# A change to a kernel

A Trainium2 kernel in raw Bass. Each change is traced through the code before it is run; then its result is given, and at the end why.

## The inputs

From the reference program:

~~~python
D_MODEL = 1024
BATCH = 1
SEQ = 1024
DEPTH = 2
N_MIXERS = 2
PLE_DIM = 256
ROPE_THETA = 10000.0
NORM_EPS = 1e-6
Q_BLOCK = 128
MLA_HEADS = 8
MLA_Q_RANK = 256
MLA_KV_RANK = 256
MLA_NOPE_DIM = 128
MLA_ROPE_DIM = 64
MLA_V_DIM = 128
MLA_WIDTH = MLA_HEADS * MLA_V_DIM
MLA_SPLITS = [MLA_Q_RANK, MLA_Q_RANK + MLA_KV_RANK, MLA_Q_RANK + MLA_KV_RANK + MLA_ROPE_DIM]
MLA_IN = MLA_Q_RANK + MLA_KV_RANK + MLA_ROPE_DIM + MLA_WIDTH
DSA_HEADS = 8
DSA_KV_HEADS = 2
DSA_HEAD_DIM = 128
DSA_WIDTH = DSA_HEADS * DSA_HEAD_DIM
IDX_HEADS = 8
IDX_DIM = 64
TOPK_MAX = 256
DSA_SIZES = [DSA_WIDTH, DSA_KV_HEADS * DSA_HEAD_DIM, DSA_KV_HEADS * DSA_HEAD_DIM,
             IDX_HEADS * IDX_DIM, IDX_DIM, IDX_HEADS, DSA_WIDTH]
DSA_SPLITS = [int(v) for v in np.cumsum(DSA_SIZES)[:-1]]
DSA_IN = int(sum(DSA_SIZES))
N_MLA_LAYERS = (DEPTH + 1) // 2
N_DSA_LAYERS = DEPTH // 2
kernel_name = "hybrid_mla_dsa_gated_ple"
_drawn_inputs = setup_inputs
def setup_inputs(seed: int = 0) -> dict:
    key = jax.random.key(seed)
    ks = jax.random.split(key, 20)
    def w(k, shape, fan_in):
        return jax.random.normal(k, shape, jnp.float32) * (fan_in ** -0.5)
    def gain(k, shape):
        return 1.0 + 0.02 * jax.random.normal(k, shape, jnp.float32)
    x = jax.random.normal(ks[0], (BATCH, SEQ, D_MODEL), jnp.float32)
    p = jax.random.normal(ks[1], (DEPTH, BATCH, SEQ, PLE_DIM), jnp.float32)
    offset = jax.random.randint(ks[2], (BATCH, 1), 0, 1024, dtype=jnp.int32)
    positions = jnp.arange(SEQ, dtype=jnp.int32)[None, :] + offset
    return {
        "x": x,
        "p": p,
        "positions": positions,
        "norm_in": gain(ks[3], (DEPTH, D_MODEL)),
        "mla_w_in": w(ks[4], (N_MLA_LAYERS, D_MODEL, MLA_IN), D_MODEL),
        "mla_q_norm": gain(ks[5], (N_MLA_LAYERS, MLA_Q_RANK)),
        "mla_kv_norm": gain(ks[6], (N_MLA_LAYERS, MLA_KV_RANK)),
        "mla_w_uq": w(ks[7], (N_MLA_LAYERS, MLA_Q_RANK, MLA_HEADS * (MLA_NOPE_DIM + MLA_ROPE_DIM)), MLA_Q_RANK),
        "mla_w_uk": w(ks[8], (N_MLA_LAYERS, MLA_KV_RANK, MLA_HEADS, MLA_NOPE_DIM), MLA_KV_RANK),
        "mla_w_uv": w(ks[9], (N_MLA_LAYERS, MLA_KV_RANK, MLA_HEADS, MLA_V_DIM), MLA_KV_RANK),
        "mla_w_out": w(ks[10], (N_MLA_LAYERS, MLA_WIDTH, D_MODEL), MLA_WIDTH),
        "dsa_w_in": w(ks[11], (N_DSA_LAYERS, D_MODEL, DSA_IN), D_MODEL),
        "dsa_w_out": w(ks[12], (N_DSA_LAYERS, DSA_WIDTH, D_MODEL), DSA_WIDTH),
        "ple_w_proj": w(ks[13], (DEPTH, PLE_DIM, D_MODEL), PLE_DIM),
        "ple_norm": gain(ks[14], (DEPTH, D_MODEL)),
        "ple_w_gate": w(ks[15], (DEPTH, D_MODEL, D_MODEL), D_MODEL),
        "final_norm": gain(ks[16], (D_MODEL,)),
    }
def setup_inputs(seed=0):
    import zlib
    import numpy as np
    out = dict(_drawn_inputs(seed))
    spreads = {}
    factors = {'norm_in': 8.0,
     'mla_q_norm': 8.0,
     'mla_kv_norm': 8.0,
     'ple_norm': 78.048,
     'final_norm': 23.399}
    for name, (base, spread) in spreads.items():
        noise = np.random.default_rng([zlib.crc32(name.encode()), seed]).standard_normal(out[name].shape)
        drawn = base * np.exp(spread * noise) if base else spread * noise
        out[name] = __import__('jax').numpy.asarray(drawn.astype(out[name].dtype))
    for name, factor in factors.items():
        out[name] = (out[name] * factor).astype(out[name].dtype)
    return out
~~~

## The kernel

This version passes the check below. Parts that the changes do not touch are left out, as marked.

~~~python
from contextlib import ExitStack
import numpy as np
import concourse.bass as bass
from concourse import mybir
ALU = mybir.AluOpType
ACT = mybir.ActivationFunctionType
F32 = mybir.dt.float32
F32R = mybir.dt.float32r
U32 = mybir.dt.uint32
I32 = mybir.dt.int32
AX_X = mybir.AxisListType.X
P = 128
S = 1024
D = 1024
T = S // P
KD = D // P
CW = 512
HEADS = 8
RANK = 256
NOPE, ROPE_D = 128, 64
MLA_SCALE = float(np.float32((NOPE + ROPE_D) ** -0.5))
HD = 128
DSA_SCALE = float(np.float32(HD ** -0.5))
KV_HEADS = 2
GROUP = HEADS // KV_HEADS
IDX_HEADS, IDX_DIM = 8, 64
IDX_SCALE = float(IDX_DIM ** -0.5)
W_IDX_SCALE = float(np.float32(IDX_HEADS ** -0.5))
TOPK = 256
FULL = TOPK // P
PLE = 256
EPS = 1e-6
NEG = -3.0e38
HALF = HD // 2
NFREQ = HALF
SCORE_AT = [P * t * (t + 1) // 2 for t in range(T + 1)]
SPREAD = T - FULL
SEARCH = [2, 4, 5, 3, 6, 7]
ACT_TILES = [3, 6, 7]
TWO_PI = 2 * np.pi
RAW_SLOTS = 3
def two_pi_parts():
    c1 = 6.28125
    bits = np.frombuffer(np.float32(TWO_PI - c1).tobytes(), np.uint32)[0] & 0xFFFFF000
    c2 = float(np.frombuffer(np.uint32(bits).tobytes(), np.float32)[0])
    return c1, c2, TWO_PI - c1 - c2
SMALL = 2
SEQ = {
# ... lines 49 to 58 left out
RES = ["ring0", "ring1", "headW"]
CHUNKS = [(lay, i) + c for lay in (0, 1) for i, c in enumerate(SEQ[lay])]
DMA_SEMS = (["raw_ld%d" % i for i in range(RAW_SLOTS)] + ["x_ld%d" % t for t in range(T)] +
            ["const_ld", "gain", "z_st0", "z_st1", "z_ld", "xin0", "xin1", "p_ld0", "p_ld1",
             "x2_st", "st0", "st1", "cs_st", "cs_ld", "t2_ld", "k0_ld", "lat_ld", "pe_st", "pe_ld0", "pe_ld1", "out_st"])
PLAIN_SEMS = ["a_full", "b_full", "hi", "lo", "sq", "rstd", "xn", "w", "zs", "rot_in", "rot",
# ... lines 65 to 68 left out
def plan():
    steps, now = [], {n: 0 for n in DMA_SEMS + PLAIN_SEMS}
    bank_free = {b: [] for b in range(8)}
    ring_at = {"A": 0, "B": 0}
    read_by = {}
    granules = [0]
    def add(kind, incs=None, ring=None, jobs=0, freed=None, wide=False, **kw):
        s = Step()
        s.kind, s.before = kind, dict(now)
        for n, k in (incs or {}).items():
            now[n] += k * (16 if n in DMA_SEMS else 1)
        s.after = dict(now)
        s.n = dict(kw)
        s.banks, s.free = [], []
        for j in range(jobs):
            if wide:
                first = (ring_at[ring] + 1) // 2 * 2 % 4
                ring_at[ring] = first + 2
                first += 4 if ring == "B" else 0
                banks = [first, first + 1]
            else:
                banks = [ring_at[ring] % 4 + (4 if ring == "B" else 0)]
                ring_at[ring] += 1
            need = {}
            for b in banks:
                for n, v in bank_free[b]:
                    need[n] = max(need.get(n, 0), v)
            s.banks.append(banks[0])
            s.free.append(sorted(need.items()))
            for b in banks:
                bank_free[b] = [(n, s.before[n] + j + 1) for n in freed]
        steps.append(s)
        return s
    def w(chunk, d):
        lay, i, name, src, c0, n, buf = chunk
        res = RES[buf]
        g = granules[0]
        granules[0] += 1
        first = (lay, i) == (0, 0)
        done = "w0" if first else "w"
        incs = {done: 1, "raw_ld%d" % (g % RAW_SLOTS): 1}
        if first:
            incs["w_hi"] = 1
        s = add("w_first" if first else "w", incs, src=src, d=d, c0=c0, cols=n, raw_free=raw_free(g),
                buf=buf, g=g, reader=read_by.get(res) if d == 0 else None)
        split_at.append((done, s.after[done]))
        w_after[(lay, i, d)] = split_at[g]
    w_after = {}
    split_at = []
    def raw_free(g):
        return split_at[g - RAW_SLOTS] if g >= RAW_SLOTS else None
    def ahead(chunk, job):
        for d in ([0, 1] if job == 0 else [job + 1] if job + 1 < KD else []):
            w(chunk, d)
    def small_piece(kind, res, k, **kw):
        g = granules[0]
        granules[0] += 1
        s = add(kind, {"w": 1, "raw_ld%d" % (g % RAW_SLOTS): 1}, piece=k, g=g, res=res,
                raw_free=raw_free(g), reader=read_by.get(res) if k == 0 else None, **kw)
        split_at.append(("w", s.after["w"]))
        return s.after["w"]
    def small_w(kind, res, pieces=2, **kw):
        return [small_piece(kind, res, k, **kw) for k in range(pieces)]
    lo_at = {}
    def norm_a(t, slot, ready, gain):
        return add("norm_a", {"sq": 1, "rstd": 1, "xn": 1}, t=t, slot=slot, ready=ready, gain=gain)
    def norm_b(t, slot, xn):
        s = add("norm_b", {"b_full": 2, "hi": 2, "lo": 2}, ring="B", jobs=2, freed=["lo"],
                t=t, slot=slot, xn=xn)
        lo_at[("act", t)] = s.after["lo"]
    def gain(which):
        return add("gain", {"gain": 1}, which=which, reader=read_by.get("G"))
    def split4(src, slot, ready, cols=CW, **kw):
        return add("split4", {"b_full": 1, "hi": 1, "lo": 1}, ring="B", jobs=1, freed=["lo"],
                   src=src, slot=slot, ready=ready, cols=cols, **kw)
    def chunk_of(lay, i):
        return next(c for c in CHUNKS if c[:2] == (lay, i))
    def next_chunk(lay, i):
        at = [c[:2] for c in CHUNKS].index((lay, i)) + 1
        return CHUNKS[at] if at < len(CHUNKS) else None
    def proj(lay, i, job, freed, incs, **kw):
        c = chunk_of(lay, i)
        half = {"z": job // 4, "kpe": job, "kiwi": job}.get(c[2])
        tiles = [job] if half is None else range(4 * half, 4 * half + 4)
        s = add("proj", dict(incs, a_full=1), ring="A", jobs=1, freed=freed, lay=lay, chunk=i, name=c[2], cols=c[5],
                buf=c[6], job=job, half=half, w_ready=[w_after[(lay, i, d)] for d in range(KD)],
                act=max(lo_at[("act", t)] for t in tiles), **kw)
        read_by[RES[c[6]]] = ("a_full", s.after["a_full"])
        return s
    add("load_x", {"x_ld0": 1}, t=0)
    add("start", {"gain": 1, "consts": 1})
    def load_x(t):
        add("load_x", {"x_ld%d" % t: 1}, t=t)
    def z_chunk(lay, i, base, prefetch=True, extra=None):
        for job in range(8):
            if prefetch:
                ahead(next_chunk(lay, i), job)
            slot = job % 2
            proj(lay, i, job, ["zs"], {"zs": 1, "z_st%d" % slot: 1}, slot=slot, base=base)
            if extra:
                extra(8 * (base // CW) + job)
    def rope_job(lay, i, job, slot, extra_inc=None, **kw):
        inc = {"rot_in": 1, "rot": 1}
        inc.update(extra_inc or {})
        return proj(lay, i, job, ["rot"], inc, slot=slot, **kw)
    def key_job(lay, i, job):
        return proj(lay, i, job, ["fk"], {"fk": 1}, slot=job)
    def key_back(lay, job, fk, **kw):
        incs = {"b_full": 1, "rot_in": 1, "rot": 1}
        if lay == 1:
            incs["widx"] = 1
        return add("key_back", incs, ring="B", jobs=1, freed=["rot"], lay=lay, job=job, fk=fk, **kw)
    def key_split(lay, job, rot):
        return split4("p1" if lay == 0 else "t2", job, ("rot", rot), dest="kpeT", j=job).after["lo"]
    normed = {}
    def norm0(t):
        normed[t] = norm_a(t, t % 2, ("x_ld%d" % t, 16), now["gain"]).after["xn"]
    first = chunk_of(0, 0)
    norm0(0)
    for d in range(3):
        w(first, d)
    norm_b(0, 0, normed[0])
    load_x(1)
    w(first, 3)
    w(first, 4)
    w(first, 5)
    norm0(1)
    load_x(2)
    w(first, 6)
    w(first, 7)
    add("small_loads", {"const_ld": 2, "lat_ld": 2})
    norm_b(1, 1, normed[1])
    load_x(3)
    for t in range(T):
        if t + 4 < T:
            load_x(t + 4)
        if t + 2 < T:
            norm0(t + 2)
        w(next_chunk(0, 0), t)
        w(next_chunk(0, 1), t)
        proj(0, 0, t, ["xn"], {"sq": 2, "rstd": 1, "xn": 1}, slot=t % 2)
        if t + 2 < T:
            norm_b(t + 2, t % 2, normed[t + 2])
    latent_rows = now["xn"]
    read_by["G"] = ("xn", now["xn"])
    tb = add("tables", {"stage": 2, "trig": 2, "cs_st": 1})
    fk = [key_job(0, 1, job).after["fk"] for job in range(2)]
    rots = []
    def z0_extra(k):
        if k in (0, 1):
            rots.append(key_back(0, k, fk[k], trig=tb.after["trig"]).after["rot"])
        elif k in (2, 3):
            lo_at["kpeT"] = key_split(0, k - 2, rots[k - 2])
        elif k in (7, 8):
            for t in range(4 * (k - 7), 4 * (k - 6)):
                lo_at["cT"] = lo_at["cT%d" % t] = split4("xr", 0, ("xn", latent_rows), dest="cT", t=t).after["lo"]
        if 8 <= k < 15:
            pe_job(k - 8)
            if k > 8:
                pe_split(k - 9)
            pe_turn(k - 8)
        if k == 14:
            pe_job(7)
            head_w.update(enumerate(small_w("head_w", "headW", pieces=3, h=0)))
        if k == 15:
            pe_split(6)
            pe_turn(7)
    def pe_job(t):
        s = add("pe_proj", {"b_full": 1}, ring="B", jobs=1, freed=["rot"], t=t,
                w_ready=pe_w[-1], c_ready=lo_at["cT%d" % t])
        pe_full[t] = (s.banks[0], s.after["b_full"])
        read_by["headW"] = ("b_full", s.after["b_full"])
    pe_full, pe_rot, head_w = {}, {}, {}
    def pe_turn(t):
        pe_rot[t] = add("pe_turn", {"rot_in": 1, "rot": 1}, t=t, bank=pe_full[t][0], full=pe_full[t][1]).after["rot"]
    def pe_split(t):
        add("pe_split", {"b_full": 2, "hi": 2, "lo": 2, "pe_st": 1}, ring="B", jobs=2, freed=["lo"], t=t,
            rot=pe_rot[t])
    def pe_load(h):
        return add("pe_load", {"pe_ld%d" % (h % 2): 1}, h=h, stored=now["pe_st"],
                   reader=now["a_full"]).after["pe_ld%d" % (h % 2)]
    z_chunk(0, 2, 0, extra=z0_extra)
    pe_w = small_w("pe_w", "headW", pieces=2)
    z_chunk(0, 3, CW, prefetch=False, extra=z0_extra)
    att = {"n": 0}
    order = [6, 7, 0, 1, 4, 5, 2, 3]
    def s_step(lay, h, qb, q_ready):
        n = att["n"]
        att["n"] += 1
        s = add("S", {"a_full": 1, "nb": 1}, ring="A", jobs=1, freed=["nb"], wide=True,
                lay=lay, h=h, qb=qb, ps=n % 3, q_ready=q_ready, pe_ld=pe_at[h] if lay == 0 else 0)
        return dict(lay=lay, ps=n % 3, qb=qb, bank=s.banks[0], nb=s.after["nb"])
    def e_step(args):
        return add("E", {"ex": 1, "pn": 1}, **args).after["pn"]
    def t_step(lay, h, qb, pn, ps):
        jobs = qb // 4 + 1
        s = add("T", {"b_full": jobs, "hi": jobs, "lo": jobs}, ring="B", jobs=jobs, freed=["lo"],
                lay=lay, qb=qb, pn=pn, ps=ps, pbuf=order.index(qb) // 2 % 2)
        return s.after["lo"]
    def pv_step(lay, h, g, pt_ready, v_ready, z_ld):
        s = add("PV", {"b_full": 1, "og": 1}, ring="B", jobs=1, freed=["og"], lay=lay, h=h, g=g,
                pbuf=order.index(2 * g) // 2 % 2, ready=max(pt_ready, v_ready), z_ld=z_ld)
        read_by["G"] = ("og", s.after["og"])
        return s
    def hproj(h, names):
        for j, name in enumerate(names):
            s = add("hproj", {"b_full": 1, "hi": 1, "lo": 1}, ring="B", jobs=1, freed=["lo"], h=h, name=name, j=j if name == "v" else j % 2,
                    w_ready=head_w[{"q": 0, "k": 1, "v": 2}[name]], c_ready=lo_at["cT"])
        read_by["headW"] = ("b_full", s.after["b_full"])
        read_by["ring1"] = ("b_full", s.after["b_full"])
        return s.after["lo"]
    def z_load(lay, h):
        s = add("z_load", {"z_ld": 1}, lay=lay, h=h, reader=read_by.get("G"),
                stored=(now["z_st0"], now["z_st1"]))
        return s.after["z_ld"]
    qk_ready = hproj(0, ["q", "q", "k", "k"])
    pe_split(7)
    add("strip", {"strip": 1}, stored=now["pe_st"])
    pe_at = {h: pe_load(h) for h in range(2)}
    v_ready = hproj(0, ["v"] * 4)
    pn = {}
    def first_rows(h, i):
        ps = att["n"] % 3
        pn[i] = (e_step(s_step(0, h, order[i], max(qk_ready, lo_at["kpeT"]))), ps)
    first_rows(0, 0)
    first_rows(0, 1)
    for h in range(HEADS):
        zl = z_load(0, h)
        more = h + 1 < HEADS
        lo = {}
        for i, qb in enumerate(order):
            if i >= 2:
                ps = att["n"] % 3
                args = s_step(0, h, qb, max(qk_ready, lo_at["kpeT"]))
                lo[i - 2] = t_step(0, h, order[i - 2], *pn[i - 2])
                pn[i] = (e_step(args), ps)
            if more and (i in (3, 5) or (i == 6 and h % 2)):
                head_w[i // 2 - 1] = small_piece("head_w", "headW", i // 2 - 1, h=h + 1)
            if i in (5, 7):
                pv_step(0, h, order[i - 5] // 2, lo[i - 4], v_ready, zl)
        read_by["kpe"] = ("a_full", now["a_full"])
        if h:
            w(chunk_of(0, 4), h)
        if h == 1:
            w(chunk_of(0, 4), 0)
        if h + 2 < HEADS:
            pe_at[h + 2] = pe_load(h + 2)
        if more:
            hproj(h + 1, ["q", "q"])
        t_step(0, h, order[6], *pn[6])
        lo[7] = t_step(0, h, order[7], *pn[7])
        if more:
            qk_ready = hproj(h + 1, ["k", "k"])
        pv_step(0, h, order[4] // 2, lo[5], v_ready, zl)
        if more:
            first_rows(h + 1, 0)
        pv_step(0, h, order[6] // 2, lo[7], v_ready, zl)
        if more:
            first_rows(h + 1, 1)
            if h % 2:
                v_ready = hproj(h + 1, ["v"] * 4)
    def tail(lay, wo0, last_gain, pa_reader):
        g1 = gain("ple%d" % lay).after["gain"]
        rows_free = now["b_full"]
        ppw = {}
        for t in range(T):
            s = add("og_split", {"hi": 1, "lo": 1}, t=t, act_free=now["b_full"])
            lo_at[("act", t)] = s.after["lo"]
        read_by["pst0"], read_by["pst1"] = pa_reader, pa_reader
        n = [0]
        def xin(t, j):
            return add("xin", {"xin%d" % (n[0] % 2): 1}, lay=lay, t=t, j=j, slot=n[0] % 2,
                       wait_add=(now["xadd"] - 1) if n[0] >= 2 else None, rows_free=rows_free,
                       x2=now["x2_st"])
        p_at = {}
        def p_load(k):
            if k < 2 * T:
                slot = k % 2
                p_at[k] = add("p_load", {"p_ld%d" % slot: 1}, lay=lay, t=k % T, slot=slot,
                              reader=read_by["pst%d" % slot]).after["p_ld%d" % slot]
        for j in range(2):
            prev = None
            for t in range(T):
                w(next_chunk(lay, wo0 + j), t)
                if j == 0 and t == 0:
                    ppw[0] = small_w("ple_w", "headW", lay=lay, j=0)[-1]
                if j == 0 and t == 2:
                    ppw[1] = small_w("ple_w", "kpe", lay=lay, j=1)[-1]
                x = xin(t, j)
                slot = n[0] % 2
                n[0] += 1
                if j == 1 and t == 0:
                    p_load(0)
                s = proj(lay, wo0 + j, t, ["xadd"], {"xadd": 1}, slot=slot, xin=x.after["xin%d" % slot], j=j)
                if j == 1:
                    if prev:
                        norm_b(prev[0], 0, prev[1])
                    a = norm_a(t, 0, ("xadd", s.after["xadd"]), g1)
                    prev = (t, a.after["xn"])
        last_rows = prev
        read_by["G"] = ("xn", now["xn"])
        g2 = gain(last_gain).after["gain"]
        gj = wo0 + 2
        n = 0
        for j in range(2):
            prev = None
            for t in range(T):
# ... lines 376 to 381 left out
                pt = add("p_split", {"hi": 1, "lo": 1}, lay=lay, t=t, slot=pslot, p_ld=p_at[n],
                         pp_done=now["b_full"])
                read_by["pst%d" % pslot] = ("lo", pt.after["lo"])
                s = proj(lay, gj + j, t, ["sg"], {"sg": 1}, slot=n % 2, j=j,
                         wait_add=now["xadd"] - 1)
                q = add("pp", {"b_full": 1, "pp": 1, "xadd": 1}, ring="B", jobs=1, freed=["pp"],
                        t=t, j=j, slot=n % 2, ready=pt.after["lo"], w_ready=ppw[j], sg=s.after["sg"])
                read_by["headW" if j == 0 else "kpe"] = ("b_full", q.after["b_full"])
                if n == 0:
                    norm_b(last_rows[0], 0, last_rows[1])
                n += 1
                if j == 1 and lay == 0:
                    if prev:
                        norm_b(prev[0], 0, prev[1])
                    add("save_x", {"x2_st": 1}, t=t, ready=q.after["xadd"])
                    a = norm_a(t, 0, ("xadd", q.after["xadd"]), g2)
                    prev = (t, a.after["xn"])
                if j == 1 and lay == 1:
                    if t:
                        add("store_out", {"out_st": 1}, t=t - 1, fin=fin)
                    fin = add("final", {"sq": 1, "rstd": 1, "fin": 1}, t=t, ready=q.after["xadd"],
                              gain=g2).after["fin"]
        if lay == 1:
            add("store_out", {"out_st": 1}, t=T - 1, fin=fin)
        read_by["G"] = ("xn", now["xn"])
        return prev
    cs = add("cs_load", {"cs_ld": 1}, pn=now["b_full"])
    last_rows = tail(0, 4, "in1", ("lo", now["lo"]))
    def idx_scores(t, q_ready):
        keys = (t + 1) * P
        for h in range(0, IDX_HEADS, 2):
            wide = keys > CW
            s = add("idx", {"b_full": 2, "relu": 2, "sc": 2}, ring="AB"[h // 2 % 2], jobs=2, freed=["relu"],
                    wide=wide, t=t, h=h, keys=keys, q_ready=max(q_ready, lo_at["kiT"]), k=idx_n[0],
                    x2=now["x2_st"], gfree=read_by["G"])
            idx_n[0] += 2
        add("idx_mask", None, t=t)
# ... lines 419 to 421 left out
    def qi_job(t):
        w(next_chunk(1, 1), t)
        return rope_job(1, 1, t, t % 2, cs=cs.after["cs_ld"]).after["rot"]
    def qi_split(t, rot):
        return add("qi_split", {"b_full": 2, "hi": 2, "lo": 2}, ring="B", jobs=2, freed=["lo"],
                   slot=t % 2, rot=rot).after["lo"]
    w(next_chunk(1, 1), 0)
    w(next_chunk(1, 1), 1)
    rot = {FULL: qi_job(FULL)}
    fk.append(key_job(1, 0, 1).after["fk"])
    rots = [key_back(1, job, fk[job]).after["rot"] for job in range(2)]
    qi_ready = {FULL: qi_split(FULL, rot[FULL])}
# ... lines 434 to 436 left out
    for t in range(FULL, T):
# ... lines 438 to 441 left out
        idx_scores(t, qi_ready[t])
    read_by["G"] = ("sc", now["sc"])
    bits = [31 - i for i in range(32)]
    def search_begin():
        if bits:
            st = add("bit", {"cand": 1, "tally": len(ACT_TILES)}, bit=bits.pop(0))
            for b in (6, 7):
                bank_free[b] = bank_free[b] + [("tally", st.after["tally"])]
            return st
    def search_end(st):
        if st:
            add("bit_end", None, bit=st.n["bit"], tally=st.after["tally"])
    def search():
        search_end(search_begin())
# ... lines 456 to 470 left out
    q_stored = (now["st0"], now["st1"])
    def t2_load(what, i, reader):
        return add("t2_load", {"t2_ld": 1}, what=what, i=i, reader=reader, stored=q_stored).after["t2_ld"]
    def q_prep(h, ld):
        s = None
        for j in range(2):
            s = split4("t2", 0, ("t2_ld", ld), dest="qT", slot2=h % 2, j=j)
        return s.after["lo"], ("b_full", s.after["b_full"])
# ... lines 479 to 481 left out
    def z_extra(k):
        search()
        if k == 3:
            first_q["ready"], rd = q_prep(0, ld)
            first_q["v_ld"] = t2_load("v", 0, rd)
        if not bits and k >= 8 and after_bits:
            kind, incs, kw = after_bits.pop(0)
            add(kind, incs, **kw)
# ... lines 490 to 494 left out
    while after_bits:
        kind, incs, kw = after_bits.pop(0)
        add(kind, incs, **kw)
    read_by["G"] = ("found", now["found"])
    act_free = now["a_full"]
    k_ready, v_ready = {}, {}
    for j in range(2):
        k_ready[0] = split4("p1", 0, ("k0_ld", k0.after["k0_ld"]), dest="kT", g=0, j=j).after["lo"]
    def v_prep(g, ld, act_free):
        s = add("v_split", {"hi": 1, "lo": 1}, g=g, ld=ld, act_free=act_free)
        v_ready[g] = s.after["lo"]
        return ("lo", s.after["lo"])
# ... lines 507 to 509 left out
    def outputs():
        hh, g, lo = ready_pv.pop(0)
        pv_step(1, hh, g, lo, v_ready[hh // GROUP], zl[hh])
        if g == order[-1] // 2 and hh + 1 < HEADS:
            zl[hh + 1] = z_load(1, hh + 1)
    def transposes():
        hh, qq, pn, ps = waiting.pop(0)
        lo = t_step(1, hh, qq, pn, ps)
        if qq % 2:
            ready_pv.append((hh, qq // 2, lo))
    zl = {0: z_load(1, 0)}
    q_at = {0: first_q["ready"]}
    for h in range(HEADS):
        if h + 1 < HEADS:
            ld = t2_load("q", h + 1, rd)
        for i, qb in enumerate(order):
            if h == 0:
                for t in (order[0:3] if i == 0 else order[i + 2:i + 3]):
                    add("mask", None, t=t, a_full=act_free, first=t == order[0])
            ps = att["n"] % 3
            args = s_step(1, h, qb, max(q_at[h], k_ready[h // GROUP]))
            pv = bool(ready_pv) and i % 2 == 1
            if len(waiting) > 1:
                transposes()
            waiting.append((h, qb, e_step(args), ps))
            if pv:
                outputs()
            if i == 2:
                w(chunk_of(1, 7), h)
            if i == 3 and h + 1 < HEADS:
                q_at[h + 1], rd = q_prep(h + 1, ld)
                if h in (0, 1):
                    ld2 = t2_load("kv"[h], 1, rd)
            if i == 6 and h == 0:
                for j in range(2):
                    s = split4("t2", 0, ("t2_ld", ld2), dest="kT", g=1, j=j)
                k_ready[1] = s.after["lo"]
                rd = ("b_full", s.after["b_full"])
            if i == 6 and h == 1:
                rd = v_prep(1, ld2, act_free)
    read_by["ring1"] = ("nb", now["nb"])
    read_by["headW"] = read_by["kpe"] = ("a_full", now["a_full"])
    outputs()
    transposes()
    transposes()
    outputs()
    tail(1, 7, "final", ("lo", now["lo"]))
    return steps, now
def build(nc, x, p, positions, norm_in, w_in0, q_norm, kv_norm, w_uq, w_uk, w_uv, w_out0, w_in1, w_out1,
          ple_proj, ple_norm, ple_gate, final_norm, freqs, out):
    steps, total = plan()
    weights = {"mla_in": w_in0, "dsa_in": w_in1, "out0": w_out0, "out1": w_out1,
               "gate0": ple_gate[0], "gate1": ple_gate[1]}
    gains = {"in0": norm_in[0:1, :], "in1": norm_in[1:2, :], "ple0": ple_norm[0:1, :], "ple1": ple_norm[1:2, :],
             "final": final_norm}
    with ExitStack() as ctx:
        def sb(name, cols, dt=F32):
            return ctx.enter_context(nc.sbuf_tensor(name, [P, cols], dt))
        act = [sb("act_hi", KD * S, F32R), sb("act_lo", KD * S, F32R)]
        ring = [sb("ring_hi", 2 * KD * CW, F32R), sb("ring_lo", 2 * KD * CW, F32R)]
        kpe = [sb("kpe_hi", S, F32R), sb("kpe_lo", S, F32R)]
        head_w = [sb("head_w_hi", 1024, F32R), sb("head_w_lo", 1024, F32R)]
        p_t = [sb("p_t_hi", PLE, F32R), sb("p_t_lo", PLE, F32R)]
        xr = sb("xr", T * D)
# ... lines 574 to 586 left out
        psum = ctx.enter_context(nc.psum_tensor("psum", [P, 8 * CW], F32))
        sem = {n: ctx.enter_context(nc.semaphore(n)) for n in DMA_SEMS + PLAIN_SEMS}
        z_dram = [nc.dram_tensor("z_scratch%d" % l, [D, S], F32, kind="Internal").ap() for l in range(2)]
        x2_dram = nc.dram_tensor("x2_scratch", [S, D], F32, kind="Internal").ap()
        q_dram = nc.dram_tensor("q_scratch", [S, D], F32, kind="Internal").ap()
        kv_dram = nc.dram_tensor("kv_scratch", [S, CW], F32, kind="Internal").ap()
        pe_dram = nc.dram_tensor("pe_scratch", [P, HEADS, S], F32, kind="Internal").ap()
        cs_dram = nc.dram_tensor("cs_scratch", [P, 1024], F32, kind="Internal").ap()
# ... lines 595 to 607 left out
        def bank(b, n=CW):
            return psum[:, b * CW:b * CW + n]
        def act_tile(part, t):
            return act[part][:].rearrange("p (d s) -> p d s", s=S)[:, :, t * P:(t + 1) * P]
        def act_at(part, d, c0, n):
            return act[part][:, d * S + c0:d * S + c0 + n]
        def w_at(part, buf, d, c0, n):
            if buf == SMALL:
                return head_w[part][:, d * P + c0:d * P + c0 + n]
            at = (buf * KD + d) * CW + c0
            return ring[part][:, at:at + n]
        CT0 = KD * CW
        PT0, V0, Q0, K0, PE0 = 0, 3072, 5120, 6144, 7168
        def pt_at(part, buf, kt, c0, n):
            at = PT0 + buf * 2048 + kt * 256 + c0
            return act[part][:, at:at + n]
        def pt_tiles(part, buf, qb, kt, kts):
            at = PT0 + buf * 2048 + kt * 256
            return act[part][:, at:at + kts * 256].rearrange("p (k c) -> p k c", c=256)[
                :, :, (qb % 2) * P:(qb % 2 + 1) * P]
        def region(part, at, c0, n):
            return act[part][:, at + c0:at + c0 + n]
        def kT1(part, g, c0, n):
            return act[part][:, 4096 + g * 1024 + c0:4096 + g * 1024 + c0 + n]
        def v1(part, g, c0, n):
            return act[part][:, 6144 + g * 1024 + c0:6144 + g * 1024 + c0 + n]
        def qT1(part, slot, c0, n):
            return (kpe, head_w)[slot][part][:, c0:c0 + n]
        def mask_at(t):
            if t < T - 1:
                return ring[0][:, KD * CW + SCORE_AT[t]:KD * CW + SCORE_AT[t + 1]]
            return ring[1][:, KD * CW:KD * CW + S]
        def qi_at(t, h):
            return head_w[t % 2][:, h * P:(h + 1) * P]
        def relu_slot(k, n):
            if n > CW:
                return (gz, t2)[k % 2][:, 0:n]
            return (gz, t2)[k // 2 % 2][:, k % 2 * CW:k % 2 * CW + n]
        def score_at(t, c0=0, n=None):
            n = (t + 1) * P - c0 if n is None else n
            return xr[:, SCORE_AT[t] + c0:SCORE_AT[t] + c0 + n]
        def small_dest(s, part):
            k = s.n["piece"]
            w = head_w[part]
            if s.kind == "pe_w":
                return [(w[:, k * CW:(k + 1) * CW], 0, CW)]
            if s.kind == "ple_w":
                return [((head_w if s.n["res"] == "headW" else kpe)[part][:, k * CW:(k + 1) * CW], 0, CW)]
            if k == 0:
                return [(w[:, 0:256], 0, 256)]
            if k == 1:
                return [(w[:, 512:768], 0, 256)]
            return [(p_t[part][:], 0, 256), (w[:, 768:1024], 256, 256)]
        def split_dest(s, part):
            dest = s.n["dest"]
            if dest == "kpeT":
                ap = kpe[part][:, s.n["j"] * CW:(s.n["j"] + 1) * CW]
            elif dest == "cT":
                t = s.n["t"]
                return ring[part][:, CT0:CT0 + 4 * S].rearrange("p (f s) -> p f s", s=S)[:, :, t * P:(t + 1) * P]
            elif dest == "qT":
                ap = qT1(part, s.n["slot2"], s.n["j"] * CW, CW)
            else:
                ap = kT1(part, s.n["g"], s.n["j"] * CW, CW)
            return ap.rearrange("p (a b) -> p a b", b=P)
        def in4(ap):
            return ap.rearrange("p (a b) -> p a b", b=P)
        block = ctx.enter_context(nc.Block())
        @block.sync
        def _(sp):
            for s in steps:
                k, n = s.kind, s.n
                if k == "start":
# ... lines 681 to 687 left out
                elif k == "load_x":
                    t = n["t"]
                    sp.dma_start(xr[:, t * D:(t + 1) * D], x[t * P:(t + 1) * P, :]).then_inc(sem["x_ld%d" % t], 16)
                elif k == "pe_split":
                    sp.wait_ge(sem["lo"], s.after["lo"])
                    t = n["t"]
                    sp.dma_start(pe_dram[:, :, t * P:(t + 1) * P],
                                 t2[:].rearrange("p (h s) -> p h s", s=P)).then_inc(sem["pe_st"], 16)
                elif k == "pe_load":
                    sp.wait_ge(sem["pe_st"], n["stored"])
                    sp.wait_ge(sem["a_full"], n["reader"])
                    h = n["h"]
                    sp.dma_start(region(h % 2, PE0, 0, S).bitcast(F32),
                                 pe_dram[:, h, :]).then_inc(sem["pe_ld%d" % (h % 2)], 16)
                elif k in ("w", "w_first", "head_w", "ple_w", "pe_w"):
                    slot = n["g"] % RAW_SLOTS
                    if n["raw_free"]:
# ... lines 705 to 711 left out
                    elif k == "ple_w":
                        r, j = n["piece"], n["j"]
                        sp.dma_start(dst, ple_proj[n["lay"], r * P:(r + 1) * P, j * CW:(j + 1) * CW]).then_inc(ld, 16)
                    elif k == "pe_w":
                        r = n["piece"]
                        sp.dma_start(dst.rearrange("p (h c) -> p h c", h=HEADS),
# ... lines 718 to 731 left out
                elif k == "gain":
                    sp.wait_ge(sem[n["reader"][0]], n["reader"][1])
                    sp.dma_start(gz[:], gains[n["which"]].partition_broadcast(P)).then_inc(sem["gain"], 16)
                elif k == "tables":
                    sp.wait_ge(sem["trig"], s.after["trig"])
                    sp.dma_start(cs_dram, cs[:]).then_inc(sem["cs_st"], 16)
                elif k == "cs_load":
                    sp.wait_ge(sem["b_full"], n["pn"])
                    sp.wait_ge(sem["cs_st"], 16)
                    sp.dma_start(cs[:], cs_dram).then_inc(sem["cs_ld"], 16)
                elif k == "proj" and n["name"] == "z":
                    sp.wait_ge(sem["zs"], s.after["zs"])
                    f = n["base"] + (n["job"] % 4) * P
                    half = n["job"] // 4
                    sp.dma_start(z_dram[n["lay"]][f:f + P, half * CW:(half + 1) * CW],
                                 (gz, p0)[n["lay"]][:, n["slot"] * CW:(n["slot"] + 1) * CW]).then_inc(sem["z_st%d" % n["slot"]], 16)
                elif k == "proj" and n["name"] in ("q", "kv"):
                    sp.wait_ge(sem["rot"], s.after["rot"])
                    if n["name"] == "kv":
# ... lines 751 to 755 left out
                elif k == "z_load":
                    sp.wait_ge(sem[n["reader"][0]], n["reader"][1])
                    sp.wait_ge(sem["z_st0"], n["stored"][0])
                    sp.wait_ge(sem["z_st1"], n["stored"][1])
# ... lines 760 to 762 left out
                    sp.wait_ge(sem["b_full"], n["rows_free"])
# ... lines 764 to 771 left out
                elif k == "p_load":
                    sp.wait_ge(sem[n["reader"][0]], n["reader"][1])
                    t = n["t"]
                    sp.dma_start(t2[:, n["slot"] * PLE:(n["slot"] + 1) * PLE].rearrange("p (r s) -> p r s", r=2),
# ... lines 776 to 781 left out
                elif k == "t2_load":
                    sp.wait_ge(sem[n["reader"][0]], n["reader"][1])
                    sp.wait_ge(sem["st0"], n["stored"][0])
                    sp.wait_ge(sem["st1"], n["stored"][1])
# ... lines 786 to 802 left out
        def _(pool):
            chain = [0]
            def linked(ins):
                chain[0] += 1
                ins.then_inc(sem["pool_chain"], 1)
                pool.wait_ge(sem["pool_chain"], chain[0])
            for s in steps:
                k, n = s.kind, s.n
                if k == "start":
# ... lines 812 to 819 left out
                    pool.wait_ge(sem["consts"], 1)
                elif k in ("w", "head_w", "ple_w", "pe_w"):
                    slot = n["g"] % RAW_SLOTS
                    pool.wait_ge(sem["raw_ld%d" % slot], s.after["raw_ld%d" % slot])
                    if n["reader"]:
                        pool.wait_ge(sem[n["reader"][0]], n["reader"][1])
                    src = raw[:, slot * CW:(slot + 1) * CW]
                    if k == "w":
# ... lines 828 to 846 left out
                elif k in ("norm_a", "final"):
# ... lines 848 to 850 left out
                    nc.gpsimd.tensor_tensor(rs[:, t:t + 1], mean[:, t:t + 1], minus_half[:, 0:1],
                                            ALU.pow).then_inc(sem["rstd"], 1)
                elif k == "proj" and n["name"] == "c":
                    c = 2 * n["slot"]
                    pool.wait_ge(sem["sq"], s.after["sq"])
# ... lines 856 to 860 left out
        def _(act_e):
            def split_hi(s, j, dst, src):
                act_e.wait_ge(sem["b_full"], s.before["b_full"] + j + 1)
                nc.scalar.activation(dst, src, ACT.Copy).then_inc(sem["hi"], 1)
            for s in steps:
                k, n = s.kind, s.n
                if k in ("norm_a", "final"):
# ... lines 868 to 884 left out
                elif k == "qi_split":
                    for j in range(2):
                        split_hi(s, j, head_w[n["slot"]][:, j * CW:(j + 1) * CW], bank(s.banks[j]))
                elif k == "tables":
                    for i in range(2):
                        act_e.wait_ge(sem["stage"], s.before["stage"] + i + 1)
                        nc.scalar.activation(cs[:, (1 - i) * CW:(2 - i) * CW], p1[:, i * CW:(i + 1) * CW],
                                             ACT.Sin).then_inc(sem["trig"], 1)
                elif k == "pe_split":
                    if s.before["pe_st"]:
                        act_e.wait_ge(sem["pe_st"], s.before["pe_st"])
                    for j in range(2):
                        act_e.wait_ge(sem["b_full"], s.before["b_full"] + j + 1)
                        nc.scalar.activation(t2[:, j * CW:(j + 1) * CW].bitcast(F32R), bank(s.banks[j]), ACT.Copy,
                                             scale=MLA_SCALE).then_inc(sem["hi"], 1)
# ... lines 900 to 945 left out
                elif k == "p_split":
                    act_e.wait_ge(sem["p_ld%d" % n["slot"]], n["p_ld"])
                    act_e.wait_ge(sem["b_full"], n["pp_done"])
                    nc.scalar.activation(p_t[0][:], t2[:, n["slot"] * PLE:(n["slot"] + 1) * PLE],
                                         ACT.Copy).then_inc(sem["hi"], 1)
                elif k == "hproj":
                    b, j, name = s.banks[0], n["j"], n["name"]
                    at = {"q": Q0, "k": K0, "v": V0}[name]
                    act_e.wait_ge(sem["b_full"], s.after["b_full"])
                    nc.scalar.activation(region(0, at, j * CW, CW), bank(b), ACT.Copy,
# ... lines 956 to 958 left out
                        act_e.wait_ge(sem["b_full"], s.before["b_full"] + j + 1)
# ... lines 960 to 979 left out
                    act_e.wait_ge(sem["b_full"], n["act_free"])
                    nc.scalar.activation(act_tile(0, t), in4(xr[:, t * D:(t + 1) * D]), ACT.Copy).then_inc(sem["hi"], 1)
# ... lines 982 to 988 left out
            def linked(ins):
                chain[0] += 1
                ins.then_inc(sem["dve_chain"], 1)
                dve.wait_ge(sem["dve_chain"], chain[0])
            def split_lo(s, j, dst, src, hi):
                dve.wait_ge(sem["hi"], s.before["hi"] + j + 1)
                nc.vector.tensor_tensor(dst, src, hi.bitcast(F32), ALU.subtract).then_inc(sem["lo"], 1)
            def rotate(s, src, groups, half, c_ap, s_ap, dsts):
                pa = p0[:, 0:2 * groups * half].rearrange("p (g u e) -> p g u e", u=2, e=half)
                pb = src
                if s.before["rot"]:
                    dve.wait_ge(sem["rot"], s.before["rot"])
                nc.vector.tensor_tensor(pa, src, c_ap, ALU.mult)
                nc.vector.tensor_tensor(pb, src, s_ap, ALU.mult).then_inc(sem["rot_in"], 1)
                dve.wait_ge(sem["rot_in"], s.after["rot_in"])
                for dst in dsts:
                    nc.vector.tensor_tensor(dst[:, :, 0, :], pa[:, :, 0, :], pb[:, :, 1, :], ALU.subtract)
                    last = nc.vector.tensor_tensor(dst[:, :, 1, :], pa[:, :, 1, :], pb[:, :, 0, :], ALU.add)
                last.then_inc(sem["rot"], 1)
            cos_all = cs[:, 0:CW].rearrange("p (t e) -> p t e", e=HALF)
            sin_all = cs[:, CW:2 * CW].rearrange("p (t e) -> p t e", e=HALF)
            def trig_tile(tab, t, step, groups):
                v = tab[:, t, 0::step]
                return v.unsqueeze(1).unsqueeze(1).to_broadcast([P, groups, 2, HALF // step])
            def trig_tiles(tab, t0):
                v = tab[:, t0:t0 + 4, 0::2]
                return v.unsqueeze(2).to_broadcast([P, 4, 2, HALF // 2])
# ... lines 1016 to 1050 left out
                    dve.wait_ge(sem["hi"], s.before["hi"])
# ... lines 1052 to 1068 left out
                    dve.wait_ge(sem["b_full"], n["full"])
                    dve.wait_ge(sem["hi"], s.before["hi"])
# ... lines 1071 to 1077 left out
                        dve.wait_ge(sem["hi"], s.before["hi"] + j + 1)
# ... lines 1079 to 1088 left out
                            dve.wait_ge(sem["hi"], s.before["hi"])
# ... lines 1090 to 1120 left out
                    dve.wait_ge(sem["b_full"], s.after["b_full"])
# ... lines 1122 to 1135 left out
                    dve.wait_ge(sem["b_full"], s.after["b_full"])
# ... lines 1137 to 1147 left out
                        dve.wait_ge(sem["hi"], s.after["hi"])
# ... lines 1149 to 1279 left out
                    dve.wait_ge(sem["b_full"], s.after["b_full"])
# ... lines 1281 to 1286 left out
                    dve.wait_ge(sem["hi"], s.after["hi"])
# ... lines 1288 to 1290 left out
                    dve.wait_ge(sem["hi"], s.after["hi"])
# ... lines 1292 to 1295 left out
            def product(dst, lhs, rhs, start, stop):
                nc.tensor.matmul(dst, lhs(1), rhs(0), start=start, stop=False)
                nc.tensor.matmul(dst, lhs(0), rhs(1), start=False, stop=False)
                return nc.tensor.matmul(dst, lhs(0), rhs(0), start=False, stop=stop)
            def bank_free(s, j=0):
                for name, v in s.free[j]:
                    pe.wait_ge(sem[name], v)
# ... lines 1303 to 1313 left out
                        last.then_inc(sem["b_full"], 1)
# ... lines 1315 to 1324 left out
                    last.then_inc(sem["b_full"], 1)
# ... lines 1326 to 1332 left out
                        last.then_inc(sem["b_full"], 1)
# ... lines 1334 to 1340 left out
                    last.then_inc(sem["b_full"], 1)
# ... lines 1342 to 1350 left out
                    last.then_inc(sem["b_full"], 1)
# ... lines 1352 to 1358 left out
                        last.then_inc(sem["b_full"], 1)
# ... lines 1360 to 1384 left out
                    last.then_inc(sem["b_full"], 1)
# ... lines 1386 to 1404 left out
                    last.then_inc(sem["b_full"], 1)
# ... lines 1406 to 1418 left out
                                last.then_inc(sem["b_full"], 1)
# ... lines 1420 to 1448 left out
                        last.then_inc(sem["b_full"], 1)
# ... lines 1450 to 1460 left out
                    last.then_inc(sem["b_full"], 1)
NAMES = ["x", "p", "positions", "norm_in", "mla_w_in", "mla_q_norm", "mla_kv_norm", "mla_w_uq", "mla_w_uk",
         "mla_w_uv", "mla_w_out", "dsa_w_in", "dsa_w_out", "ple_w_proj", "ple_norm", "ple_w_gate", "final_norm"]
def kernel(**inputs):
# ... lines 1465 to 1471 left out
    h = {n: nc.dram_tensor("in_" + n, a.shape, mybir.dt.from_np(a.dtype), kind="ExternalInput").ap()
         for n, a in arrays.items()}
    out = nc.dram_tensor("out", (1, S, D), F32, kind="ExternalOutput").ap()
# ... lines 1475 to 1482 left out
~~~

## The check

Each version is built for the chip and then run in the instruction-level simulator with its race detector on. The run must end, and the outputs must be finite and agree with the reference within bounds. A version can fail by a data race, a semaphore race, a deadlock, NaN or inf, wrong values, a read of memory that it has not written, or a refusal by the build. The simulator fills memory that was never written with NaN and refuses most reads of bytes that still belong to an earlier tile.

## Change 1, to the kernel above

~~~diff
--- before.py
+++ after.py
@@ -219,26 +219,30 @@
             rots.append(key_back(0, k, fk[k], trig=tb.after["trig"]).after["rot"])
         elif k in (2, 3):
             lo_at["kpeT"] = key_split(0, k - 2, rots[k - 2])
-        elif k in (7, 8):
-            for t in range(4 * (k - 7), 4 * (k - 6)):
+        elif k in (4, 5):
+            for t in range(4 * (k - 4), 4 * (k - 3)):
                 lo_at["cT"] = lo_at["cT%d" % t] = split4("xr", 0, ("xn", latent_rows), dest="cT", t=t).after["lo"]
-        if 8 <= k < 15:
-            pe_job(k - 8)
-            if k > 8:
-                pe_split(k - 9)
-            pe_turn(k - 8)
-        if k == 14:
+        if k == 5:
+            pe_w.extend(small_w("pe_w", "headW", pieces=2))
+        if 6 <= k < 13:
+            pe_job(k - 6)
+            if k > 6:
+                pe_split(k - 7)
+            pe_turn(k - 6)
+        if k == 12:
             pe_job(7)
             head_w.update(enumerate(small_w("head_w", "headW", pieces=3, h=0)))
-        if k == 15:
+        if k == 13:
             pe_split(6)
             pe_turn(7)
+        if k == 15:
+            pe_split(7)
     def pe_job(t):
         s = add("pe_proj", {"b_full": 1}, ring="B", jobs=1, freed=["rot"], t=t,
                 w_ready=pe_w[-1], c_ready=lo_at["cT%d" % t])
         pe_full[t] = (s.banks[0], s.after["b_full"])
         read_by["headW"] = ("b_full", s.after["b_full"])
-    pe_full, pe_rot, head_w = {}, {}, {}
+    pe_full, pe_rot, head_w, pe_w = {}, {}, {}, []
     def pe_turn(t):
         pe_rot[t] = add("pe_turn", {"rot_in": 1, "rot": 1}, t=t, bank=pe_full[t][0], full=pe_full[t][1]).after["rot"]
     def pe_split(t):
@@ -248,7 +252,6 @@
         return add("pe_load", {"pe_ld%d" % (h % 2): 1}, h=h, stored=now["pe_st"],
                    reader=now["a_full"]).after["pe_ld%d" % (h % 2)]
     z_chunk(0, 2, 0, extra=z0_extra)
-    pe_w = small_w("pe_w", "headW", pieces=2)
     z_chunk(0, 3, CW, prefetch=False, extra=z0_extra)
     att = {"n": 0}
     order = [6, 7, 0, 1, 4, 5, 2, 3]
@@ -282,7 +285,6 @@
                 stored=(now["z_st0"], now["z_st1"]))
         return s.after["z_ld"]
     qk_ready = hproj(0, ["q", "q", "k", "k"])
-    pe_split(7)
     add("strip", {"strip": 1}, stored=now["pe_st"])
     pe_at = {h: pe_load(h) for h in range(2)}
     v_ready = hproj(0, ["v"] * 4)
@@ -300,6 +302,8 @@
             if i >= 2:
                 ps = att["n"] % 3
                 args = s_step(0, h, qb, max(qk_ready, lo_at["kpeT"]))
+                if i == 7 and more:
+                    next_qk = hproj(h + 1, ["q", "q", "k", "k"])
                 lo[i - 2] = t_step(0, h, order[i - 2], *pn[i - 2])
                 pn[i] = (e_step(args), ps)
             if more and (i in (3, 5) or (i == 6 and h % 2)):
@@ -313,18 +317,16 @@
             w(chunk_of(0, 4), 0)
         if h + 2 < HEADS:
             pe_at[h + 2] = pe_load(h + 2)
-        if more:
-            hproj(h + 1, ["q", "q"])
         t_step(0, h, order[6], *pn[6])
         lo[7] = t_step(0, h, order[7], *pn[7])
         if more:
-            qk_ready = hproj(h + 1, ["k", "k"])
+            qk_ready = next_qk
+            first_rows(h + 1, 0)
         pv_step(0, h, order[4] // 2, lo[5], v_ready, zl)
         if more:
-            first_rows(h + 1, 0)
+            first_rows(h + 1, 1)
         pv_step(0, h, order[6] // 2, lo[7], v_ready, zl)
         if more:
-            first_rows(h + 1, 1)
             if h % 2:
                 v_ready = hproj(h + 1, ["v"] * 4)
     def tail(lay, wo0, last_gain, pa_reader):
~~~

### Trace

1. The hunks, in order.
 - `z0_extra`: the `cT` splits move from k = 7, 8 to k = 4, 5 (`ring` from `CT0`, ring B banks, `b_full`/`hi`/`lo`). `pe_w` goes to k = 5 (`head_w`). The `pe_job`/`pe_split`/`pe_turn` run moves from k = 8..15 to k = 6..13 (`t2`, `rot`, `pe_st`). `head_w` for h = 0 moves to k = 12, and `pe_split(7)` to k = 15.
 - `pe_w` becomes a list made before the chunks, and the assignment between the two `z_chunk` calls goes.
 - `pe_split(7)` after `hproj(0, ...)` is removed.
 - Head loop, i = 7: `hproj(h + 1, ["q","q","k","k"])` is placed between S and T (`Q0`, `K0` in `act`, four ring B banks).
 - Head end: the old `hproj` calls go, and each `first_rows` moves one PV earlier.

2. Which ring buffer does `cT` occupy? `split_dest` returns `ring[part][:, CT0:CT0 + 4 * S]` with `CT0 = KD * CW` = 4096. That is columns 4096..8191. `w_at` places chunk data at `(buf * KD + d) * CW`, so buf 1 occupies 4096 + 512d, d = 0..7, the same 4096 columns.

3. Which z chunk sits in buf 1? The `SEQ` lines are left out, so this comes from printed lines. Each z chunk covers four 128-row feature blocks (`f = n["base"] + (n["job"] % 4) * P`, bases 0 and `CW`), so it is 512 columns wide. Buf `SMALL` steps by only `d * P` and cannot hold it. `z_chunk(0, 2, 0)` calls `ahead(next_chunk(lay, i), job)` and fills chunk 3 while chunk 2 is read, so the two use different rings. In the version that passes, `cT` tiles 0..3 are split at k = 7 and tiles 4..7 at k = 8, and `cT` is then kept for the heads while chunk 3 is read by jobs k = 8..15. Chunk 3 therefore cannot be in ring1. It is in ring0, and chunk 2 is in ring1.

4. The old timing against that layout. `extra` is called after `proj` in each job. k = 7 is the call after job 7, the last reader of chunk 2. The first `cT` transpose then stood behind job 7 on PE, and the ACT copy waited for its `b_full`. Matmuls complete in program order according to the Trainium skill's TensorE page, so that wait covered all chunk 2 reads.

5. The new timing. At k = 4, `for t in range(4 * (k - 4), 4 * (k - 3))` gives t = 0..3. Tile t writes columns 4096 + 1024f + 128t, f = 0..3. For t = 0..3 this covers 4096..4607, 5120..5631, 6144..6655 and 7168..7679, which are the blocks d = 0, 2, 4, 6 of chunk 2. At k = 5, t = 4..7 covers d = 1, 3, 5, 7. Jobs 5, 6 and 7 of chunk 2 remain after k = 4, and each contracts over all `KD` = 8 blocks.

6. Does any wait stop the `cT` write until job 7 has read? `split4` has freed `lo`, ready `("xn", latent_rows)` and no ring reader. Its hi copy follows `b_full` of its own transposes, which are queued before job 5. Nothing printed makes it wait for `a_full` of jobs 5..7. The exact `split4` ACT lines are left out, but the step record carries no such value; `s.before` could at most cover job 4.

7. Does anything make job 5 wait for the write, so that it would be ordered though wrong? `proj` takes `w_ready` (chunk 2 loads, long done), `act` (the old `lo_at[("act", t)]`), and the bank. Ring A bank reuse needs the `zs` of the job four earlier, job 1 for job 5. That is before the splits in the plan. So job 5 on PE reads ring1 while ACT writes hi and DVE writes lo of tile 0, with no semaphore either way. At least job 5 has an unordered overlap. Even if timing put the writes first, jobs 5..7 would use latents as weights, so the values would be wrong as well.

8. Would something earlier stop the run? `pe_w` exists before the first `z_chunk`, is filled at k = 5, and `pe_w[-1]` is first read at k = 6. `small_piece` piece 0 takes `read_by.get("headW")`, the kpe chunk's `a_full` if that chunk is in `SMALL`, issued earlier. No name error arises, and no wait on a later step.

9. `pe_job` at k = 12: tile 6, then split 5 and turn 6, then tile 7. Its bank is freed by `before["rot"] + 1`, which is turn 7. `t2` reuse in `pe_split` is held by `pe_st`; split 7 at k = 15 precedes `strip`, whose `stored=now["pe_st"]` still counts it. The `head_w` piece 0 reader is `b_full` after `pe_job(7)`.

10. Head loop: `hproj(h + 1)` at i = 7 follows `s_step` for `order[7]`, the last S of head h. ACT overwrites `Q0`/`K0` only after the `hproj` `b_full`, which lies behind that S on PE. `j % 2` gives 0, 1, 0, 1 for the columns. Pieces 0 and 1 are queued at i = 3 and 5. The next piece 0 waits for a `b_full` past the k jobs. V is still reprojected after the last PV of an odd head that has a next one.

11. `first_rows(h + 1, 0)` uses slot n % 3 last held by n - 3 = 8h + 5, transposed at i = 7. The second reuses 8h + 6, also transposed by then. The waits inside E are left out, but the plan order stays sound. PV and `z_load` keep the `og` chain.

12. Weighing. The attention reorder traces clean. The `cT` move puts latents into ring1 three jobs before chunk 2 is finished, and between the first of them and job 5 there is no wait in either direction. The overlap between ACT's hi writes and PE's job 5 reads does not depend on a rare schedule, and the race detector should meet it before any output comparison. Wrong values are the second consequence. The forecast is a data race.

Verdict before the run: it fails with a data race (chance of passing: 3 in 100).

### Result

The version failed with a data race.

~~~text
RaceCondition: Single-core race (core 0)
WRITE(ring_hi) without proper synchronization with prior op READ(ring_hi) which is PE instruction #459, but this WRITE is only synchronized with PE instructions through #448.
Prior Instruction I-7894 :  PE Matmult out=[dt.float32@psum_set+1536:[[4096, 128], [1, 512]]] in=[dt.float32r@act_hi_set+512:[[8192, 128], [1, 512]], dt.float32r@ring_hi_set+4224:[[8192, 128], [1, 128]]] start_tensor_calc=False stop_tensor_calc=False tile_size=(128, 128) tile_position=(0, 0) 
Current Instruction I-2493 : ACT Activation wait:S[b_full]>=22 out=[dt.float32r@ring_hi_set+4224:[[8192, 128], [1024, 4], [1, 128]]] in=[dt.float32@psum_set+2560:[[4096, 128], [1, 512]], 0, 1, 0] func=ActivationFunctionType.Copy  update:S[hi]++1
~~~

## Trying a fix

Step 6 found it: no wait covers jobs 5..7. Offset 4224 is tile 1's first column (step 7 names tile 0), and job 5 reads those weights as PE #459; ACT's `b_full>=22` covers PE only through #448. The splits must follow job 7, and `pe_job(0)` must follow them.

~~~diff
--- before.py
+++ after.py
@@ -220,18 +220,18 @@
         elif k in (2, 3):
             lo_at["kpeT"] = key_split(0, k - 2, rots[k - 2])
-        elif k in (4, 5):
-            for t in range(4 * (k - 4), 4 * (k - 3)):
+        elif k == 7:
+            for t in range(T):
                 lo_at["cT"] = lo_at["cT%d" % t] = split4("xr", 0, ("xn", latent_rows), dest="cT", t=t).after["lo"]
         if k == 5:
             pe_w.extend(small_w("pe_w", "headW", pieces=2))
-        if 6 <= k < 13:
-            pe_job(k - 6)
-            if k > 6:
-                pe_split(k - 7)
-            pe_turn(k - 6)
-        if k == 12:
+        if 7 <= k < 14:
+            pe_job(k - 7)
+            if k > 7:
+                pe_split(k - 8)
+            pe_turn(k - 7)
+        if k == 13:
             pe_job(7)
             head_w.update(enumerate(small_w("head_w", "headW", pieces=3, h=0)))
-        if k == 13:
+        if k == 14:
             pe_split(6)
             pe_turn(7)
~~~

At k = 7 every `cT` transpose stands behind job 7 on PE, so each copy's `b_full` covers chunk 2's last read. The `pe` run starts after those splits, one job earlier than in the original, and `pe_split(7)` stays at k = 15. Eight splits in a row reuse ring B banks as before. The remaining risk is the head reorder, never reached, whose E and PV waits are left out; the printed plan order holds there, so a pass is likely. Chance of passing: 83 in 100.

The patched version passed the check.

The run confirms that with the splits behind job 7 no race is left, and that the head reorder passes; the patched version was not run on a chip.

"The splits must follow job 7" is too wide: tiles 0 and 4 share columns with jobs 0 and 4 alone. `pe_job(0)` needs just tile 0's split. The patch cures the fault; the splits of tiles 0..3 are back at the original k = 7, and the `pe` run keeps one of its two jobs' lead.

## Why change 1 failed

A write into a reused ring needs, directly or through another engine's increment, a wait whose count includes the last matmul that reads those columns or one queued behind it, or else an explicit drain. Before the change `elif k in (7, 8):` queued the transposes behind job 7, and the `b_full` wait protected the chunk because matmuls complete in program order.

The Trainium skill's architecture page calls unsynchronised access to shared memory a real hazard; a chip could multiply by latents as weights (not run).

The trace in hindsight. The forecast was right, by the real cause; steps 5 and 6 decided it.

Step 7 is false in "job 5 on PE reads ring1 while ACT writes hi and DVE writes lo of tile 0". Job 5 reads columns 128..255 of each 512-column block; tile 0 writes columns 0..127, and tile 1 writes 128..255.

Step 3 inferred the ring with `SEQ` left out; the message's 4224 confirms it. Step 6 leaned on unseen `split4` lines; the wait for 22 settles the hi copy: 16 from `norm_b`, 2 from `key_back`, 2 from `key_split`, then tiles 0 and 1. Step 8 hedged on the kpe chunk's buffer, which the printed code settles: its weights load while chunk 0 is being read and chunk 2 is being loaded into ring1, so it must be in `SMALL`. The attention reorder of steps 10 and 11 stands in the patched version, so the check accepts it.

To carry over. When a write into a reused weight ring moves earlier in a job loop, list the matmuls still to read those columns, and check that the write's wait counts, directly or through another engine's increment, the last of them or a matmul queued after it, or that an explicit drain orders the pair.
